# A change to a kernel

A Trainium2 kernel in raw Bass. Each change is traced through the code before it is run; then its result is given, and at the end why.

## The inputs

From the reference program:

~~~python
D_MODEL = 1024
BATCH = 1
SEQ = 256
DEPTH = 2
D_MIX = D_MODEL
RET_HEADS = 4
RET_HEAD_DIM = 128
RET_WIDTH = RET_HEADS * RET_HEAD_DIM
RET_CHUNK = 128
GDN_HEADS = 4
GDN_HEAD_DIM = 128
GDN_WIDTH = GDN_HEADS * GDN_HEAD_DIM
GDN_CHUNK = 64
CONV_K = 5
D_FF = 2816
MEM_LEN = 256
XATTN_HEADS = 4
XATTN_HEAD_DIM = D_MODEL // XATTN_HEADS
ROPE_BASE = 10000.0
NORM_EPS = 1e-6
N_SUBLAYERS = 4
IN_COLS = 4 * RET_WIDTH + 4 * GDN_WIDTH + 4 * GDN_HEADS
IN_SPLITS = (RET_WIDTH, 2 * RET_WIDTH, 3 * RET_WIDTH, 4 * RET_WIDTH,
             4 * RET_WIDTH + 3 * GDN_WIDTH, 4 * RET_WIDTH + 4 * GDN_WIDTH,
             4 * RET_WIDTH + 4 * GDN_WIDTH + 2 * GDN_HEADS)
DEPTH_2 = 1
CHUNK = 64
D_MIX_2 = D_MODEL
N_GROUPS = 4
GW = D_MIX_2 // N_GROUPS
HEAD_DIM = 64
N_HEADS_GROUP = GW // HEAD_DIM
ATTN_LEFT_CHUNKS = 8
N_BAND = ATTN_LEFT_CHUNKS + 1
REL_CLIP = 256
ATTN_SCALE = HEAD_DIM ** -0.5
NEG_INF = -1e30
RWKV_W_RANK = 32
RWKV_A_RANK = 32
RWKV_G_RANK = 64
LRU_CONV = 4
def setup_inputs(seed=0):
    out = dict(first_inputs(seed))
    for name, value in second_inputs(seed + 1).items():
        if name != "x":
            out[name + "_2"] = value
    return out
def setup_inputs(seed=0):
    import zlib
    import numpy as np
    out = dict(_drawn_inputs(seed))
    spreads = {}
    factors = {'gdn_norm': 3.545,
     'norm_mix_post_2': 2.952,
     'norm_mlp_pre_2': 2.791,
     'norm_mlp_post_2': 3.252,
     'attn_rel_bias_2': 5.705,
     'hgrn_norm_2': 5.191,
     'rwkv_w2_2': 4.658,
     'rwkv_a0_2': 5.795,
     'rwkv_ln_w_2': 5.56,
     'rwkv_ln_b_2': 25.096,
     'lru_conv_b_2': 28.24,
     'lru_wa_2': 139.944,
     'lru_ba_2': 200.0,
     'lru_bx_2': 200.0,
     'lru_wx_2': 34.208,
     'lru_lambda_2': 25.224,
     'lru_conv_w_2': 8.0}
    for name, (base, spread) in spreads.items():
        noise = np.random.default_rng([zlib.crc32(name.encode()), seed]).standard_normal(out[name].shape)
        drawn = base * np.exp(spread * noise) if base else spread * noise
        out[name] = __import__('jax').numpy.asarray(drawn.astype(out[name].dtype))
    for name, factor in factors.items():
        out[name] = (out[name] * factor).astype(out[name].dtype)
    return out
~~~

## The kernel

This version passes the check below. Parts that the changes do not touch are left out, as marked.

~~~python
from contextlib import ExitStack
import numpy as np
import concourse.bass as bass
from concourse import mybir
F32 = mybir.dt.float32
F32R = mybir.dt.float32r
I32 = mybir.dt.int32
ALU = mybir.AluOpType
ACT = mybir.ActivationFunctionType
AXX = mybir.AxisListType.X
MUL, ADD, SUB, MAX, MIN = ALU.mult, ALU.add, ALU.subtract, ALU.max, ALU.min
P = 128
TOK = 256
NT = TOK // P
D = 1024
KD = D // P
DEPTH = 2
D_FF = 2816
HEADS = 4
# ... lines 20 to 23 left out
NSLOT = 5
LEVELS = (1, 2, 4, 8, 16, 32, 64)
class Queue:
    def __init__(self, sem):
        self.sem, self.count, self.steps, self.seen = sem, 0, [], {}
    def wait(self, marks):
        for sem, value in marks:
            if self.seen.get(sem.name, 0) < value:
                self.seen[sem.name] = value
                self.steps.append(lambda e, s=sem, v=value: e.wait_ge(s, v))
    def do(self, after, *instructions):
        self.wait(after)
        self.steps += [lambda e, f=f: f() for f in instructions[:-1]]
        self.steps.append(lambda e, f=instructions[-1]: f().then_inc(self.sem, 1))
        self.count += 1
        return (self.sem, self.count)
    def last(self):
        return [(self.sem, self.count)] if self.count else []
    def dma(self, after, sem, total, dst, src):
        self.wait(after)
        self.steps.append(lambda e: e.dma_start(dst, src).then_inc(sem, 16))
        return (sem, total)
# ... lines 46 to 79 left out
def build(nc, a, out, dbg=None):
    _, const_at = shape_constants()
    with ExitStack() as ctx:
        def sb(name, shape, dt=F32):
            return ctx.enter_context(nc.sbuf_tensor(name, shape, dt))
# ... lines 85 to 87 left out
        V, S, G, T = nc.vector, nc.scalar, nc.gpsimd, nc.tensor
        psum = ctx.enter_context(nc.psum_tensor("psum", [P, 8, 512], F32))
        ring = sb("weight_ring", [P, NSLOT, SLAB])
        slot_landed = [sem(f"slab_landed{s}") for s in range(NSLOT)]
        slot_loads = [0] * NSLOT
        slot_free = [[] for _ in range(NSLOT)]
        x = sb("x", [P, NT, D])
        xnT = sb("xnT", [P, KD, TOK])
        memkT = sb("memkT", [P, KD, TOK])
        memv = sb("memv", [P, NT, D])
        mixT = xnT
        consts = sb("consts", [P, max(e for _, e in const_at.values())])
        gains = sb("gains", [P, 96])
        taps = sb("taps", [P, 120])
        vecs = sb("vecs", [P, 48])
        post_w = sb("post_w", [P, 1, D])
# ... lines 104 to 109 stand in the diff
        ARENA = 27648
        arena_base = (nc.sbuf_usable_end - 4 * ARENA) // 32 * 32
        arena = nc.alloc_sbuf_tensor_at("arena", [P, ARENA], F32, offset=arena_base)
        NHL = 4
        w_hl = nc.alloc_sbuf_tensor_at("w_hi_lo", [P, NHL, 2, SLAB], F32R, offset=arena_base + 4 * (ARENA - 4096 * NHL))
        x_hl = nc.alloc_sbuf_tensor_at("x_hi_lo", [P, 2, KD, TOK], F32R, offset=arena_base + 4 * (ARENA - 4096 * NHL - 4096))
        NH = 3
        h_hl = nc.alloc_sbuf_tensor_at("h_hi_lo", [P, NH, 2, 2, TOK], F32R, offset=arena_base + 4 * (ARENA - 4096 * NHL - 4096 - 1024 * NH))
        hl_free = [[] for _ in range(NHL)]
        stage_scratch = arena[:, 0:NT * D].rearrange("p (t n) -> p t n", t=NT)
        arena_at, keep_tail = [0], [False]
        tail_2k = arena[:, ARENA - 2048:ARENA]
        memT = tail_2k.rearrange("p (k t) -> p k t", k=KD)
        def carve(*shape):
            n = int(np.prod(shape))
            assert arena_at[0] + n <= ARENA, (arena_at, n)
            v = arena[:, arena_at[0]:arena_at[0] + n]
            arena_at[0] += n
            assert arena_at[0] <= ARENA - (2048 if keep_tail[0] else 0), arena_at
            names = "abcd"[:len(shape)]
            if len(shape) == 1:
                return v
            return v.rearrange(f"p ({' '.join(names)}) -> p {' '.join(names)}",
                               **{names[k]: shape[k] for k in range(1, len(shape))})
        def C(name):
            lo, hi = const_at[name]
# ... lines 136 to 140 left out
        def stage_start(held):
            for q in (pe, dve, act, pool):
                q.wait(held)
            arena_at[0] = 0
        def V_(after, *f):
            return dve.do(after, *f)
        load_sems = {}
        def load(dst, src, after=(), group="setup"):
# ... lines 149 to 153 left out
        bank_free = [[] for _ in range(8)]
# ... lines 155 to 171 left out
        def mm(o, l, r, start=True, stop=True):
            return lambda: T.matmul(o, l, r, start=start, stop=stop)
        def tr(o, i):
            k = i.partition_size()
            b = i.base_partition()
            return lambda: T.transpose(o, i, ident[b:b + k, 0:k])
        def project_T(w, c0, srcT, after, banks=(4, 5, 6, 7)):
            s, wv, landed = slab(*columns(w, c0))
            b, free = take(banks)
            ops = [mm(psum[:, b, 256 * j:256 * j + 256], wv[:, k, P * j:P * j + P], srcT[:, k, :],
                      k == 0, k == KD - 1) for j in range(2) for k in range(KD)]
            m = pe.do([landed] + free + after, *ops)
            slot_free[s] = [m]
            return b, psum[:, b, :].rearrange("p (j t) -> p j t", j=2), m
        def project_N(w, c0, srcT, after, n=256, banks=(4, 5, 6, 7)):
            s, wv, landed = slab(*columns(w, c0, n))
            b, free = take(banks)
            ops = [mm(psum[:, b, n * t:n * t + n], srcT[:, k, P * t:P * t + P], wv[:, k, :],
                      k == 0, k == KD - 1) for t in range(NT) for k in range(KD)]
            m = pe.do([landed] + free + after, *ops)
            slot_free[s] = [m]
            return b, psum[:, b, 0:2 * n].rearrange("p (t n) -> p t n", t=2), m
# ... lines 194 to 207 stand in the diff
        cuts = [0]
        class SplitStream:
            def __init__(self, sources, following=None):
                self.sources, self.cut, self.used, self.following = sources, [], 0, following
# ... lines 212 to 214 left out
            def ahead(self, n):
                while len(self.cut) < min(self.used + n, len(self.sources)):
                    n_cut = len(self.cut)
                    s, view, landed = self.loaded[n_cut] if n_cut < len(self.loaded) else slab(*self.sources[n_cut])
                    k = cuts[0] % NHL
                    cuts[0] += 1
                    m = split(ring[:, s, :], w_hl[:, k, 0, :], w_hl[:, k, 1, :], [landed] + hl_free[k])
                    slot_free[s] = [m]
                    n_cols = self.sources[len(self.cut)][2]
                    self.cut.append((k, [w_hl[:, k, i, :].rearrange("p (k n) -> p k n", n=n_cols) for i in range(2)], m))
                over = self.used + n - len(self.sources)
                if over > 0 and self.following:
                    self.following.ahead(over)
            def next(self):
                self.used += 1
                return self.cut[self.used - 1]
# ... lines 231 to 246 left out
        def split_out(stream, lhs, first, after):
            k_, w, m = stream.next()
            free = [m_ for b in range(4) for m_ in bank_free[b]] if first else []
            m = pe.do([m] + free + after, *[op for t in range(NT) for n in range(2) for op in out_products(w, lhs, t, n, first, False)])
            hl_free[k_] = [m]
            return m
# ... lines 253 to 273 left out
        bank_free[4] = [gains_set]
        for q in (pe, act, pool, dve):
            q.wait([first, gains_set, half_set])
        vec_at = {}
# ... lines 278 to 281 left out
        def late_loads():
# ... lines 283 to 292 left out
            vec_at["end"] = r
# ... lines 294 to 298 left out
        def late_setup(landed):
            for q in (pe, dve, act, pool):
                q.wait([landed])
            n = vec_at["end"]
            b, free = take()
            t0 = pe.do(free, tr(psum[:, b, 0:120], late_staging[0:120, 0, :]), tr(psum[:, b, 256:256 + n], late_staging[0:n, 1, :]))
# ... lines 305 to 311 stand in the diff
        def inverse_root(dst, src, after, scale, eps=EPS, gain=1.0):
            p, n = dst.shape
            m = V_(after, lambda: V.tensor_scalar(dst, src, scale / gain ** 2, eps / gain ** 2, MUL, ADD))
            return pool.do([m], lambda: G.tensor_tensor(dst, dst, minus_half[0:p, 0:n], ALU.pow))
        def normed_rows(src, scaled, t, after):
            m = act.do(after, lambda: S.activation(scaled[:, t, :], src[:, t, :], ACT.Square, accum_out=ssq[:, t:t + 1]))
            root = inverse_root(inv_rms[:, t:t + 1], ssq[:, t:t + 1], [m], 1.0 / D)
            return root
        def normed_columns(src, scaled, dstT, gain_at, t, root, split_too, banks, held):
            marks = []
            for g in range(2):
                half = slice(512 * g, 512 * g + 512)
                m = act.do([root], lambda half=half: S.mul(scaled[:, t, half], src[:, t, half], inv_rms[:, t:t + 1]))
# ... lines 325 to 333 left out
                marks.append((g, piece, mv))
            ready = []
            for g, piece, mv in marks:
                if split_too:
                    hi, lo = (x_hl[:, i, 4 * g:4 * g + 4, P * t:P * t + P] for i in range(2))
                    mh = act.do([mv] + held, lambda hi=hi, piece=piece: S.copy(hi, piece))
                    mv = V_([mh], lambda hi=hi, lo=lo, piece=piece: V.tensor_tensor(lo, piece, hi.bitcast(F32), SUB))
                ready.append(mv)
            return ready
        def norm_T(src, dstT, gain_at, scaled, after, split_too=False, banks=(4, 5, 6, 7)):
# ... lines 344 to 349 stand in the diff
            MAGIC = 12582912.0
            m = V_([], lambda: V.tensor_copy(ang, posi[:, :]))
            m = V_([m], lambda: V.tensor_scalar(ang, ang, C("freq"), None, MUL))
            for table, shift in ((sinT, 0.0), (cosT, 0.25)):
                m = V_([m], lambda s=shift: V.tensor_scalar(turns, ang, float(1 / (2 * np.pi)), s, MUL, ADD))
                m = V_([m], lambda: V.tensor_scalar(turns, turns, MAGIC, MAGIC, ADD, SUB))
# ... lines 356 to 359 left out
                m = V_([m], lambda: V.tensor_scalar(red, red, -3.1415925, None, MAX))
                act.do([m], lambda tb=table: S.activation(tb[:, :], red, ACT.Sin))
        def load_post(src, k):
            return load(post_w[:, k, :], src.partition_broadcast(P), x_marks[0] + x_marks[1], group="post_gain")
        normed = [None]
        def residual(done, wmark, half, following_norm, held=()):
# ... lines 366 to 373 left out
            def add(t, root):
                ma = V_([root, wmark], lambda: V.scalar_tensor_tensor(sc[t][:, 0], h[t][:, 0], inv_rms[:, t:t + 1], w[:, 0], MUL, MUL))
                mp = pool.do([ma], lambda: G.tensor_tensor(x[:, t, 0:512], x[:, t, 0:512], stage_scratch[:, t, 0:512], ADD))
                mb = V_([], lambda: V.scalar_tensor_tensor(sc[t][:, 1], h[t][:, 1], inv_rms[:, t:t + 1], w[:, 1], MUL, MUL))
# ... lines 378 to 404 left out
        def ffn(stream, post_src, following_norm, aside=None):
# ... lines 406 to 410 left out
            ready = normed[0]
            h_ready, h_read, h32_read = [None] * n_groups, [[] for _ in range(NH)], [[], []]
            half_of = lambda g: (lambda h, j: h_hl[:, g % NH, h, j, :])
            for i in range(n_groups):
# ... lines 415 to 436 left out
                if i == 0:
                    wmark = load_post(post_src, 0)
# ... lines 439 to 442 left out
                else:
                    g = i - 1
                    done = split_out_last(stream, [half_of(g), half_of(i)], [[h_ready[g]], [h_ready[i]]])
# ... lines 446 to 450 left out
        def inverses(systems, size, per, masks, levels, fill, LM, W, taken, banks):
# ... lines 452 to 460 left out
            for n in range(len(levels)):
# ... lines 462 to 482 left out
                for s, st in enumerate(state):
                    b2, b2v, free2 = bank()
                    m2 = pe.do([st["w"]] + free2 + st["x"], *[mm(b2v[:, h, :], st["X"][:, h, :], W[0:p, s, h, :]) for h in range(per)])
                    st["w_read"] = [m2]
                    if not last:
                        b1, b1v, free1 = bank()
                        m1 = pe.do(free1, *[mm(b1v[:, h, :], W[0:p, s, h, :], st["X"][:, h, :]) for h in range(per)])
# ... lines 490 to 503 left out
        def mixer(l, following):
            stage_start(held)
            w = a["w_in"][l]
            W = 512
            BANKS = (2, 3, 4, 5, 6, 7)
# ... lines 509 to 604 left out
            L, X, XT = carve(4, 4, P), carve(4, 4, P), carve(4, 4, P)
# ... lines 606 to 656 left out
            def rotary(i):
# ... lines 658 to 661 left out
                ms = V_([m] + ret["pt"][i % 2], lambda: V.tensor_tensor(rot_s, pv, sinT[:, :].unsqueeze(1).to_broadcast([P, 2, TOK]), MUL))
# ... lines 663 to 666 left out
            def retain(h):
                gf, gb = lg[:, 8 * l + h:8 * l + h + 1], lg[:, 8 * l + 4 + h:8 * l + 5 + h]
                dh, PT = decay[h % 2], pt_ring[h % 2].rearrange("p a b -> p (a b)")
# ... lines 670 to 786 left out
            done = project_out(a["w_out"][l], mixT, mixed)
# ... lines 788 to 792 left out
        def to_T(src, dstT, after, tiles=range(KD)):
            marks = []
            tiles = list(tiles)
            for t in range(NT):
                for g in range(0, len(tiles), 4):
                    n = min(4, len(tiles) - g)
                    b, free = take()
                    m = pe.do(after + free, *[tr(psum[:, b, P * j:P * j + P], src[:, t, P * (g + j):P * (g + j + 1)]) for j in range(n)])
# ... lines 801 to 803 left out
                    marks.append(m)
            return marks
        def cross_sources(l):
            return [columns(a["xattn_q"][l], 256 * i) for i in range(4)] + [rows(a["xattn_o"][l], 2 * i) for i in range(4)]
        def cross(l, stream):
            stage_start(held)
            stream.ahead(4)
# ... lines 811 to 855 stand in the diff
            held[:] = everything()
            residual(done, wmark, 1.0, (32 * l + 24, True))
        def mlp_sources():
# ... lines 859 to 885 left out
        def mixer2(following):
# ... lines 887 to 892 left out
            A0, H0, R0, U0 = 0, 768, 1792, 2688
            ready = normed[0][0] + normed[0][1]
            colT = lambda c0: project_T(w, c0, xnT, ready, banks=WORK8)
            colN = lambda c0: project_N(w, c0, xnT, ready, banks=WORK8)
            def kept(job, dst, fn=None, after=(), **kw):
                b, pv, m = job
                if fn is None:
                    m = act.do([m] + list(after), lambda: S.copy(dst, pv))
                else:
                    m = act.do([m] + list(after), lambda: S.activation(dst, pv, fn, **kw))
                bank_free[b] = [m]
                return m
            def half_sums(src, after):
# ... lines 906 to 911 stand in the diff
            pm = []
            for i in range(3):
                pm.append(kept(colT(R0 + 256 * i), pc[:, 2 * i:2 * i + 2, 1:TOK + 1]))
            s, wv, landed = slab(*columns(w, R0 + 768, P))
            b, free = take(WORK8)
            m = pe.do([landed] + free + ready, *[mm(psum[:, b, 0:256], wv[:, k, :], xnT[:, k, :], k == 0, k == KD - 1) for k in range(KD)])
            slot_free[s] = [m]
# ... lines 919 to 924 stand in the diff
            for h in range(4):
                load(reach[:, h, :], bass.AP(rb.tensor, h * 513 + 1, [[1, P], [1, 384]]), group="small2")
            lora = carve(256)
            load(lora[0:32, :], a["rwkv_w2_2"][0], group="small2")
            load(lora[32:64, :], a["rwkv_a2_2"][0], group="small2")
            load(lora[64:128, :], a["rwkv_g2_2"][0], group="small2")
            gate_w = carve(2, 2, P)
            zm = pool.do([], lambda: G.memset(gate_w, 0.0))
            for k, name in enumerate(("lru_wa_2", "lru_wx_2")):
                for n in range(4):
                    small2 = load(gate_w[64 * (n % 2):64 * (n % 2) + 64, k, n // 2, 64 * (n % 2):64 * (n % 2) + 64],
                                  a[name][0, n], [zm], group="small2")
            wmark = load_post(a["norm_mix_post_2"][0], 0)
            m = V_(pm + [zc], lambda: V.tensor_tensor(xs, pc[:, :, 0:TOK], pc[:, :, 1:TOK + 1], SUB))
            xm = V_([m], *[lambda k=k: V.scalar_tensor_tensor(xs[:, k, :], xs[:, k, :], vec("rwkv_mu_2", k), pc[:, k, 1:TOK + 1], MUL, ADD)
# ... lines 940 to 951 stand in the diff
            bank_free[b] = [m]
            lwm = V_([m], lambda: V.tensor_scalar(lw, lw, -float(np.exp(-0.5)), None, MUL))
            (b, ml) = banks3[1]
            am = act.do([ml], *[lambda j=j, b=b: S.activation(aT[:, j, :], psum[:, b, 256 * j:256 * j + 256], ACT.Sigmoid, bias=vec("rwkv_a0_2", j)) for j in range(2)])
            bank_free[b] = [am]
# ... lines 957 to 974 stand in the diff
            e1 = act.do([cm], lambda: S.activation(ecum, cum, ACT.Exp))
            e2 = act.do([cm], lambda: S.activation(eneg, cum, ACT.Exp, scale=-1.0))
            e3 = act.do([m], lambda: S.activation(eprev, eprev, ACT.Exp))
            alpha, betaT, khat, rhat = eprev, carve(2, TOK), carve(2, TOK), carve(2, TOK)
            alm = pool.do([e3, kkm], lambda: G.tensor_tensor(alpha, eprev, kk, MUL))
            m = pool.do([kkm, am, e2], lambda: G.tensor_tensor(betaT, kk, aT, MUL))
            btm = pool.do([m], lambda: G.tensor_tensor(betaT, betaT, eneg, MUL))
            khm = pool.do([k2m, e2], lambda: G.tensor_tensor(khat, k2, eneg, MUL))
            rhm = pool.do([e1, xm], lambda: G.tensor_tensor(rhat, rT, ecum, MUL))
            natb, natk, natv = carve(4, 256), carve(4, 256), carve(4, 256)
            natm = []
            for src, dst, dep, sign in ((betaT, natb, btm, -1.0), (khat, natk, khm, 1.0), (vT, natv, xm, 1.0)):
# ... lines 987 to 997 left out
            for s2 in range(2):
                for key, left, right, dst, mask in (("L", alpha, betaT, Lr, None), ("A", khat, alpha, Ak, "before"),
                                                    ("B", betaT, rhat, Rb, "upto"), ("K", khat, rhat, Rk, "upto")):
                    for e in range(2):
# ... lines 1002 to 1008 left out
                        if mask is None:
                            m = act.do([m], lambda o=o, bv=bv: S.copy(o, bv))
                        else:
                            m = V_([m], lambda o=o, bv=bv, mask=mask: V.tensor_tensor(
                                o, bv, C(mask)[0:64, 0:64].unsqueeze(1).to_broadcast([64, 4, 64]), MUL))
                        bank_free[b] = [m]
# ... lines 1015 to 1032 stand in the diff
                ops = [mm(psum[:, b, 0:128], qa[hb:hb + 64, j, 0:128], ka[hb:hb + 64, j, 0:128], True, False),
                       mm(psum[:, b, 0:128], C("flip"), reach[:, h, 128:256], False, True),
# ... lines 1035 to 1040 stand in the diff
                       lambda b=b: V.tensor_reduce(top[:, h, 1:2], psum[:, b, 128:384], AXX, MAX))
                m = V_([m], lambda: V.tensor_scalar(top[:, h], top[:, h], -1.0, None, MUL))
                for t, (lo_, hi_) in enumerate(((0, 128), (128, 384))):
                    m = act.do([m, xm], lambda b=b, t=t, lo_=lo_, hi_=hi_: S.activation(
                        prob[:, h].rearrange("p a b -> p (a b)")[:, lo_:hi_], psum[:, b, lo_:hi_], ACT.Exp,
# ... lines 1046 to 1055 stand in the diff
                m = V_([m, mr], *[lambda b=b, t=t: V.tensor_scalar(ya[:, t, 64 * h:64 * h + 64], psum[:, b, 64 * t:64 * t + 64],
# ... lines 1057 to 1069 stand in the diff
                                                                 vec("lru_conv_b_2", j), MUL, ADD))
# ... lines 1071 to 1140 stand in the diff
            stm = pool.do([], lambda: G.memset(ST, 0.0))
            avm = []
            for c in range(4):
                b, free = take((0, 1))
                m = pe.do(pair_m["A"] + natm + free, *[mm(psum[0:64, b, 64 * h:64 * h + 64], Ak[0:64, c // 2, 4 * (c % 2) + h, :], natv[0:64, c, 64 * h:64 * h + 64]) for h in range(4)])
                m = act.do([m] + inverted, lambda c=c, b=b: S.copy(av[0:64, c, :], psum[0:64, b, 0:256]))
# ... lines 1147 to 1201 left out
            for v in range(64 + LAG):
                if v < 64:
# ... lines 1204 to 1210 left out
                    ma = V_([mi, marks["hf"]] + a_read[k], lambda k=k, b=b: V.tensor_tensor(add_b[k], flat(kb), psum[:, b, :], MUL))
                    ms = V_([ma, fz] + s_read[k], lambda k=k: V.tensor_tensor_scan(st_b[k], flat(fb), add_b[k], 0.0, MUL, ADD))
                    a_read[k] = [ms]
                    mz = pool.do([ms, marks["hq"]] + z_read[kz], lambda k=k, kz=kz: G.tensor_tensor(z_b[kz], st_b[k], flat(qb), MUL))
# ... lines 1215 to 1231 left out
            m2 = act.do([m], lambda: S.activation(sq4, ybh, ACT.Square))
            m2 = V_([m2], lambda: V.tensor_reduce(r8, sq4, AXX, ADD))
            m2 = inverse_root(r8.rearrange("p t h -> p (t h)"), r8.rearrange("p t h -> p (t h)"), [m2], 1.0 / 64)
            m = V_([m2], lambda: V.tensor_tensor(ybh, ybh, r8.unsqueeze(3).to_broadcast([P, NT, 4, 64]), MUL))
            m = V_([m], lambda: V.tensor_tensor(yb, yb, hgn[:, :].unsqueeze(1).to_broadcast([P, NT, 256]), MUL))
            ybm = V_([m, marks["hg"]], lambda: V.tensor_tensor(yb, yb, gbn, MUL))
# ... lines 1238 to 1242 left out
            b, pv, ms = half_sums(flat(yT), [m])
# ... lines 1244 to 1246 left out
            b, pv, ms = half_sums(flat(t1), [ms])
# ... lines 1248 to 1253 left out
            ms = V_([m], *[lambda j=j: V.scalar_tensor_tensor(t1[:, j, :], rT[:, j, :], vec("rwkv_r_k_2", j), k2[:, j, :], MUL, MUL) for j in range(2)])
            b, pv, ms = half_sums(flat(t1), [ms])
            ms = V_([ms], lambda pv=pv: V.tensor_tensor(t1, pv, vT, MUL))
# ... lines 1257 to 1259 left out
            m1 = V_([marks["yd"]], lambda: V.tensor_copy(mixT[:, 6:8, :], yd))
# ... lines 1261 to 1265 left out
            done = project_out(a["w_out_2"][0], mixT, mixed)
# ... lines 1267 to 1271 left out
        def relu2_mlp(stream):
            stage_start(held)
            stream.ahead(3)
            wmark = load_post(a["norm_mlp_post_2"][0], 0)
            scaled = carve(NT, D)
            n_groups = MLP // 256
            ready = normed[0]
            h32 = carve(2, 2, TOK)
            h_ready, h_read = [None] * n_groups, [[] for _ in range(NH)]
            half_of = lambda g: (lambda h, j: h_hl[:, g % NH, h, j, :])
# ... lines 1282 to 1303 left out
        sp.wait([wm] + [(s, n) for s, n in load_sems.values()])
# ... lines 1305 to 1331 left out
~~~

## The check

Each version is built for the chip and then run in the instruction-level simulator with its race detector on. The run must end, and the outputs must be finite and agree with the reference within bounds. A version can fail by a data race, a semaphore race, a deadlock, NaN or inf, wrong values, a read of memory that it has not written, or a refusal by the build. The simulator fills memory that was never written with NaN and refuses most reads of bytes that still belong to an earlier tile. The race detector takes semaphore waits and drains, with what follows from them, as order. Queue order serves between TensorE's matmuls and transposes, except in the row-tile case below; on another engine it does not order a compute instruction's write after an earlier compute instruction's read, whatever the distance. It also counts as data races, when nothing orders them, two engines on one PSUM bank and 32-partition quadrant, reads included; two matmuls from different row tiles of one tiling mode into one bank and quadrant; and two Pool instructions in which different Q7 cores both read or both write the same 16 partitions, the cores being counted from each operand's start partition. A wait on an engine's compute instruction covers its earlier compute instructions. Most reads of SBUF or PSUM bytes last written under another tensor's name are refused, padding included.

## Change 1, to the kernel above

~~~diff
--- before.py
+++ after.py
@@ -104,6 +104,9 @@
         cosT = sb("cosT", [P, TOK])
         sinT = sb("sinT", [P, TOK])
         ssq = sb("ssq", [P, 4])
+        sp_l = sb("softplus_lambda", [P, 2])[:, :]
+        lt, lb = sb("lambda_steps", [P, 6]), sb("forget_floor", [P, 8])
+        lt, lb = (v[:, :].rearrange("p (a b) -> p a b", b=2) for v in (lt, lb))
         inv_rms = sb("inv_rms", [P, 4])
         softmax_s = sb("softmax_s", [P, 16])
         minus_half = sb("minus_half", [P, 16])
@@ -194,14 +197,14 @@
         def project_out(w, srcT, after):
             slabs = [slab(*rows(w, r0)) for r0 in range(0, KD, 2)]
             free = [m for b in range(4) for m in bank_free[b]]
-            done = []
-            for t in range(NT):
-                for i, (s, wv, landed) in enumerate(slabs):
-                    done.append(pe.do([landed] + free + after,
-                                      *[mm(psum[:, 2 * t + n, :], srcT[:, 2 * i + j, P * t:P * t + P], wv[:, j, 512 * n:512 * n + 512],
-                                           i + j == 0, 2 * i + j == KD - 1) for j in range(2) for n in range(2)]))
-                    slot_free[s] = done[-1:]
-            return [done[len(slabs) - 1], done[-1]]
+            done = {}
+            for i, t in ((0, 0), (0, 1), (1, 0), (1, 1), (2, 0), (3, 0), (2, 1), (3, 1)):
+                s, wv, landed = slabs[i]
+                done[i, t] = pe.do([landed] + free + after,
+                                   *[mm(psum[:, 2 * t + n, :], srcT[:, 2 * i + j, P * t:P * t + P], wv[:, j, 512 * n:512 * n + 512],
+                                        i + j == 0, 2 * i + j == KD - 1) for j in range(2) for n in range(2)])
+                slot_free[s] = [done[i, t]]
+            return [done[3, t] for t in range(NT)]
         def split(src, hi, lo, after):
             mh = act.do(after, lambda: S.copy(hi, src))
             return V_([mh], lambda: V.tensor_tensor(lo, src, hi.bitcast(F32), SUB))
@@ -305,7 +308,10 @@
             m = V_([t0], lambda: V.tensor_copy(taps[:, :], psum[:, b, 0:120]),
                    lambda: V.tensor_copy(vecs[:, 0:n], psum[:, b, 256:256 + n]))
             bank_free[b] = [m]
+            for q in (dve, act):
+                q.wait([m])
             rotary_tables()
+            recurrent_constants()
         def vec(name, k=0):
             c = vec_at[name] + k
             return vecs[:, c:c + 1]
@@ -344,6 +350,30 @@
             roots = [normed_rows(src, scaled, t, after[t]) for t in range(NT)]
             ready = [normed_columns(src, scaled, dstT, gain_at, t, roots[t], split_too, banks, []) for t in range(NT)]
             return [ready[0][0], ready[1][0]], [ready[0][1], ready[1][1]]
+        def recurrent_constants():
+            lam = vecs[:, vec_at["lru_lambda_2"]:vec_at["lru_lambda_2"] + 2]
+            e_, z_, q_ = lt[:, 0], lt[:, 1], lt[:, 2]
+            ml = act.do([], lambda: S.activation(e_, lam, ACT.Abs))
+            ml = act.do([ml], lambda: S.activation(e_, e_, ACT.Exp, scale=-1.0))
+            ml = V_([ml], lambda: V.tensor_scalar(z_, e_, 2.0, None, ADD))
+            ml = V_([ml], lambda: V.reciprocal(z_, z_))
+            ml = V_([ml], lambda: V.tensor_tensor(z_, z_, e_, MUL))
+            ml = V_([ml], lambda: V.tensor_tensor(q_, z_, z_, MUL))
+            ml = V_([ml], lambda: V.tensor_scalar(e_, q_, 1.0 / 17, 1.0 / 15, MUL, ADD))
+            for n in (13, 11, 9, 7, 5, 3, 1):
+                ml = V_([ml], lambda: V.tensor_tensor(e_, e_, q_, MUL))
+                ml = V_([ml], lambda n=n: V.tensor_scalar(e_, e_, 1.0 / n, None, ADD))
+            ml = V_([ml], lambda: V.tensor_tensor(z_, z_, e_, MUL))
+            ml = V_([ml], lambda: V.tensor_scalar(q_, lam, -1.0, 0.0, MUL, MAX))
+            ml = V_([ml], lambda: V.scalar_tensor_tensor(sp_l, z_, 2.0, q_, MUL, ADD))
+            lgt = vecs[:, vec_at["hgrn_lb_logits_2"]:vec_at["hgrn_lb_logits_2"] + 2]
+            m = V_([], lambda: V.tensor_tensor(lb[:, 0], lgt, lgt, SUB))
+            m = act.do([m], lambda: S.activation(lb[:, 0], lb[:, 0], ACT.Exp))
+            m = V_([m], lambda: V.reciprocal(lb[:, 1], lb[:, 0]))
+            m = V_([m], lambda: V.tensor_tensor(lb[:, 0], lb[:, 0], lb[:, 1], MUL))
+            m = V_([m], lambda: V.tensor_tensor(lb[:, 2], lb[:, 0], lb[:, 0], SUB))
+            m = V_([m], lambda: V.tensor_scalar(lb[:, 2], lb[:, 2], 0.0, None, MAX))
+            ml = V_([m], lambda: V.tensor_scalar(lb[:, 3], lb[:, 2], -1.0, 1.0, MUL, ADD))
         def rotary_tables():
             ang, turns, red = (memkT[:, k, :] for k in range(3))
             TWO_PI = (6.28125, 0.0019350051879882812, float(2 * np.pi - 6.28125 - 0.0019350051879882812))
@@ -811,45 +841,66 @@
             scaled = carve(NT, D)
             ready = normed[0]
             qT, oT = xnT, carve(KD, TOK)
-            qm = []
-            for i in range(4):
+            qm, weighed, spread, om = [], {}, {}, {}
+            def query(i):
                 b, pv, m = split_project_T(stream, ready)
-                m = act.do([m] + ready[0] + ready[1], lambda i=i, pv=pv: S.copy(qT[:, 2 * i:2 * i + 2, :], pv))
+                m = act.do([m] + ready[0] + ready[1], lambda: S.copy(qT[:, 2 * i:2 * i + 2, :], pv))
                 bank_free[b] = [m]
                 qm.append(m)
-            stream.ahead(4)
-            wmark = load_post(a["norm_post"][l, 2], 0)
             prob, PT = scaled.rearrange("p t (h m) -> p h t m", h=HEADS), carve(HEADS, NT, TOK)
             top, total = (softmax_s[:, 8 * k:8 * k + 8].rearrange("p (h t) -> p h t", h=HEADS) for k in range(2))
             scale = 256 ** -0.5
-            om = []
-            for h in range(HEADS):
+            def weigh(h):
                 b, free = take()
                 m = pe.do([qm[h]] + free, *[mm(psum[:, b, 256 * t:256 * t + 256], qT[:, 2 * h + k, P * t:P * t + P], memkT[:, 2 * h + k, :], k == 0, k == 1)
                                             for t in range(NT) for k in range(2)])
                 pv = psum[:, b, :].rearrange("p (t m) -> p t m", t=2)
-                m = V_([m], lambda h=h, pv=pv: V.tensor_reduce(top[:, h], pv, AXX, MAX))
-                m = V_([m], lambda h=h: V.tensor_scalar(top[:, h], top[:, h], -scale, None, MUL))
+                m = V_([m], lambda: V.tensor_reduce(top[:, h], pv, AXX, MAX))
+                m = V_([m], lambda: V.tensor_scalar(top[:, h], top[:, h], -scale, None, MUL))
                 for t in range(NT):
-                    m = act.do([m], lambda h=h, t=t, pv=pv: S.activation(prob[:, h, t, :], pv[:, t, :], ACT.Exp, bias=top[:, h, t:t + 1],
-                                                                        scale=scale, accum_out=total[:, h, t:t + 1]))
-                bank_free[b] = [m]
-                m = V_([m], lambda h=h: V.reciprocal(total[:, h], total[:, h]))
-                m = V_([m], *[lambda h=h, t=t: V.tensor_scalar(prob[:, h, t, :], prob[:, h, t, :], total[:, h, t:t + 1], None, MUL) for t in range(2)])
+                    m = act.do([m], lambda t=t: S.activation(prob[:, h, t, :], pv[:, t, :], ACT.Exp, bias=top[:, h, t:t + 1],
+                                                             scale=scale, accum_out=total[:, h, t:t + 1]))
+                bank_free[b] = [m]
+                m = V_([m], lambda: V.reciprocal(total[:, h], total[:, h]))
+                weighed[h] = V_([m], *[lambda t=t: V.tensor_scalar(prob[:, h, t, :], prob[:, h, t, :], total[:, h, t:t + 1], None, MUL)
+                                       for t in range(2)])
+            def turn_over(h):
                 b, free = take()
-                m = pe.do([m] + free, *[tr(psum[:, b, 256 * j + P * t:256 * j + P * t + P], prob[:, h, t, P * j:P * j + P]) for j in range(2) for t in range(2)])
-                m = V_([m], lambda h=h, b=b: V.tensor_copy(PT[:, h], psum[:, b, :].rearrange("p (j t) -> p j t", j=2)))
-                bank_free[b] = [m]
+                m = pe.do([weighed[h]] + free, *[tr(psum[:, b, 256 * j + P * t:256 * j + P * t + P], prob[:, h, t, P * j:P * j + P])
+                                                 for j in range(2) for t in range(2)])
+                spread[h] = V_([m], lambda: V.tensor_copy(PT[:, h], psum[:, b, :].rearrange("p (j t) -> p j t", j=2)))
+                bank_free[b] = [spread[h]]
+            def attend(h):
                 b, free = take()
-                m = pe.do([m] + free, *[mm(psum[:, b, 256 * e:256 * e + 256], memv[:, j, 256 * h + P * e:256 * h + P * e + P], PT[:, h, j, :], j == 0, j == 1)
-                                        for e in range(2) for j in range(2)])
-                m = act.do([m], lambda h=h, b=b: S.copy(oT[:, 2 * h:2 * h + 2, :], psum[:, b, :].rearrange("p (j t) -> p j t", j=2)))
-                bank_free[b] = [m]
-                om.append(split(oT[:, 2 * h:2 * h + 2, :], x_hl[:, 0, 2 * h:2 * h + 2, :], x_hl[:, 1, 2 * h:2 * h + 2, :], [m]))
+                m = pe.do([spread[h]] + free, *[mm(psum[:, b, 256 * e:256 * e + 256], memv[:, j, 256 * h + P * e:256 * h + P * e + P], PT[:, h, j, :], j == 0, j == 1)
+                                                for e in range(2) for j in range(2)])
+                m = act.do([m], lambda: S.copy(oT[:, 2 * h:2 * h + 2, :], psum[:, b, :].rearrange("p (j t) -> p j t", j=2)))
+                bank_free[b] = [m]
+                om[h] = split(oT[:, 2 * h:2 * h + 2, :], x_hl[:, 0, 2 * h:2 * h + 2, :], x_hl[:, 1, 2 * h:2 * h + 2, :], [m, qm[3]])
             half_of = lambda n: (lambda h, j: x_hl[:, h, 2 * n + j, :])
-            for i in range(2):
-                stream.ahead(3)
-                split_out(stream, half_of(i), i == 0, [om[i]])
+            query(0)
+            wmark = load_post(a["norm_post"][l, 2], 0)
+            query(1)
+            stream.ahead(2)
+            weigh(0)
+            query(2)
+            weigh(1)
+            stream.ahead(2)
+            turn_over(0)
+            query(3)
+            weigh(2)
+            turn_over(1)
+            attend(0)
+            weigh(3)
+            stream.ahead(2)
+            turn_over(2)
+            attend(1)
+            split_out(stream, half_of(0), True, [om[0]])
+            stream.ahead(2)
+            turn_over(3)
+            attend(2)
+            split_out(stream, half_of(1), False, [om[1]])
+            attend(3)
             stream.ahead(3)
             done = split_out_last(stream, [half_of(2), half_of(3)], [[om[2]], [om[3]]])
             stream.ahead(2)
@@ -906,6 +957,29 @@
                 b, free = take(WORK8)
                 m = pe.do(list(after) + free, mm(psum[:, b, :], C("half"), src))
                 return b, psum[:, b, :].rearrange("p (j t) -> p j t", j=2), m
+            qa, ka, va = carve(2, TOK), carve(2, TOK), carve(NT, 256)
+            marks = {}
+            def attention_in():
+                b, pv, m = colT(A0)
+                marks["q"] = act.do([m], lambda pv=pv: S.mul(qa, pv, 64 ** -0.5))
+                bank_free[b] = [marks["q"]]
+                marks["k"] = kept(colT(A0 + 256), ka)
+                marks["v"] = kept(colN(A0 + 512), va)
+            qb, fb, ib, kb = carve(2, TOK), carve(2, TOK), carve(2, TOK), carve(2, TOK)
+            gbn = carve(NT, 256)
+            def recurrence_query():
+                marks["hq"] = kept(colT(H0), qb, ACT.Silu)
+            def recurrence_gates():
+                b, pv, m = colT(H0 + 256)
+                m1 = act.do([m], lambda pv=pv: S.activation(fb, pv, ACT.Sigmoid))
+                m2 = act.do([m1], lambda pv=pv: S.activation(kb, pv, ACT.Sigmoid, scale=-1.0))
+                bank_free[b] = [m2]
+                marks["hf"] = V_([m2], *[lambda j=j: V.tensor_scalar(fb[:, j, :], fb[:, j, :], lb[:, 3, j:j + 1], lb[:, 2, j:j + 1], MUL, ADD) for j in range(2)],
+                                 *[lambda j=j: V.tensor_scalar(kb[:, j, :], kb[:, j, :], lb[:, 3, j:j + 1], None, MUL) for j in range(2)])
+            def recurrence_values():
+                marks["hi"] = kept(colT(H0 + 512), ib)
+            def recurrence_gate():
+                marks["hg"] = kept(colN(H0 + 768), gbn, ACT.Silu)
             pc = carve(7, TOK + 1)
             xs = carve(7, TOK)
             zc = pool.do([], lambda: G.memset(pc[:, :, 0:1], 0.0))
@@ -919,6 +993,7 @@
             m = act.do([m], lambda b=b: S.copy(pc[:, 6, 1:TOK + 1], psum[:, b, 0:256]))
             bank_free[b] = [m]
             pm.append(m)
+            attention_in()
             sp.wait(held)
             reach = carve(4, 384)
             rb = a["attn_rel_bias_2"]
@@ -940,12 +1015,22 @@
                            for k in (6, 2, 3, 0, 1, 4, 5)])
             rT, kT0, vT, lo = xs[:, 0:2, :], xs[:, 2:4, :], xs[:, 4:6, :], xs[:, 6, :]
             m1 = act.do([xm], lambda: S.activation(lo[64:128, :], lo[64:128, :], ACT.Sigmoid))
-            m = act.do([xm], lambda: S.activation(lo[0:32, :], lo[0:32, :], ACT.Tanh))
+            mtanh = act.do([xm], lambda: S.activation(lo[0:32, :], lo[0:32, :], ACT.Tanh))
+            kk, k2, t1 = carve(2, TOK), carve(2, TOK), carve(2, TOK)
+            flat = lambda v: v.rearrange("p j t -> p (j t)")
+            m = V_([xm], *[lambda j=j: V.tensor_scalar(kk[:, j, :], kT0[:, j, :], vec("rwkv_k_k_2", j), None, MUL) for j in range(2)])
+            m2 = V_([m], lambda: V.tensor_tensor(t1, kk, kk, MUL))
+            b, pv, m2 = half_sums(flat(t1), [m2])
+            m2 = act.do([m2], lambda pv=pv: S.activation(t1, pv, ACT.Sqrt))
+            bank_free[b] = [m2]
+            m2 = V_([m2], lambda: V.tensor_scalar(t1, t1, 1e-12, None, MAX))
+            m2 = V_([m2], lambda: V.reciprocal(t1, t1))
+            kkm = V_([m2], lambda: V.tensor_tensor(kk, kk, t1, MUL))
             lw, aT, gT = carve(2, TOK), carve(2, TOK), carve(2, TOK)
             banks3 = []
             for p0, p1 in ((0, 32), (32, 64), (64, 128)):
                 b, free = take(WORK8)
-                ml = pe.do([m, m1, small2] + free, *[mm(psum[:, b, 256 * j:256 * j + 256], lora[p0:p1, P * j:P * j + P], lo[p0:p1, :]) for j in range(2)])
+                ml = pe.do([mtanh, m1, small2] + free, *[mm(psum[:, b, 256 * j:256 * j + 256], lora[p0:p1, P * j:P * j + P], lo[p0:p1, :]) for j in range(2)])
                 banks3.append((b, ml))
             (b, ml) = banks3[0]
             m = act.do([ml], *[lambda j=j, b=b: S.activation(lw[:, j, :], psum[:, b, 256 * j:256 * j + 256], ACT.Sigmoid, bias=vec("rwkv_w0_2", j)) for j in range(2)])
@@ -957,18 +1042,11 @@
             (b, ml) = banks3[2]
             gm = act.do([ml], lambda b=b: S.copy(gT, psum[:, b, :].rearrange("p (j t) -> p j t", j=2)))
             bank_free[b] = [gm]
-            kk, k2, t1 = carve(2, TOK), carve(2, TOK), carve(2, TOK)
-            flat = lambda v: v.rearrange("p j t -> p (j t)")
-            m = V_([xm], *[lambda j=j: V.tensor_scalar(kk[:, j, :], kT0[:, j, :], vec("rwkv_k_k_2", j), None, MUL) for j in range(2)])
-            m2 = V_([m], lambda: V.tensor_tensor(t1, kk, kk, MUL))
-            b, pv, m2 = half_sums(flat(t1), [m2])
-            m2 = act.do([m2], lambda pv=pv: S.activation(t1, pv, ACT.Sqrt))
-            bank_free[b] = [m2]
-            m2 = V_([m2], lambda: V.tensor_scalar(t1, t1, 1e-12, None, MAX))
-            m2 = V_([m2], lambda: V.reciprocal(t1, t1))
-            kkm = V_([m2], lambda: V.tensor_tensor(kk, kk, t1, MUL))
+            recurrence_query()
             m = V_([am], *[lambda j=j: V.tensor_scalar(k2[:, j, :], aT[:, j, :], 1.0, vec("rwkv_k_a_2", j), SUB, MUL) for j in range(2)])
             k2m = V_([m], lambda: V.scalar_tensor_tensor(k2, k2, 1.0, kT0, ADD, MUL))
+            recurrence_gates()
+            recurrence_values()
             cum, ecum, eneg, eprev = carve(2, TOK), carve(2, TOK), carve(2, TOK), carve(2, TOK)
             cm = V_([lwm], *[lambda j=j: V.tensor_tensor_scan(cum[:, j, :], C("resets"), lw[:, j, :], 0.0, MUL, ADD) for j in range(2)])
             m = V_([cm], lambda: V.tensor_tensor(eprev, cum, lw, SUB))
@@ -1015,18 +1093,10 @@
                         if key == "B":
                             m = pool.do([m], lambda o=o: G.tensor_scalar(o, o, -1.0, None, MUL))
                         pair_m[key].append(m)
-            qa, ka, va = carve(2, TOK), carve(2, TOK), carve(NT, 256)
             prob = shaped(pc.rearrange("p a b -> p (a b)")[:, 0:1536], 4, 3)
             PTa = carve(4, 3, P)
-            ya = carve(NT, 256)
+            ya, yb = carve(NT, 256), eneg
             top, total = carve(4, 2), carve(4, 2)
-            marks = {}
-            def attention_in():
-                b, pv, m = colT(A0)
-                marks["q"] = act.do([m], lambda pv=pv: S.mul(qa, pv, 64 ** -0.5))
-                bank_free[b] = [marks["q"]]
-                marks["k"] = kept(colT(A0 + 256), ka)
-                marks["v"] = kept(colN(A0 + 512), va)
             def attention_head(h):
                 hb, j = 64 * (h % 2), h // 2
                 b, free = take(WORK8)
@@ -1035,6 +1105,7 @@
                        mm(psum[:, b, 128:384], qa[hb:hb + 64, j, 128:256], ka[hb:hb + 64, j, :], True, False),
                        mm(psum[:, b, 128:384], C("flip"), reach[:, h, 0:256], False, True)]
                 m = pe.do([marks["q"], marks["k"], small2] + free, *ops)
+                yield
                 m = V_([m], lambda b=b: V.tensor_tensor(psum[:, b, 64:128], psum[:, b, 64:128], C("barred"), ADD),
                        lambda b=b: V.tensor_tensor(psum[:, b, 320:384], psum[:, b, 320:384], C("barred"), ADD))
                 m = V_([m], lambda b=b: V.tensor_reduce(top[:, h, 0:1], psum[:, b, 0:128], AXX, MAX),
@@ -1046,10 +1117,12 @@
                         bias=top[:, h, t:t + 1], accum_out=total[:, h, t:t + 1]))
                 bank_free[b] = [m]
                 mr = V_([m], lambda: V.reciprocal(total[:, h], total[:, h]))
+                yield
                 b, free = take(WORK8)
                 m = pe.do([m] + free, *[tr(psum[:, b, P * k:P * k + P], prob[:, h, k, :]) for k in range(3)])
                 m = act.do([m], lambda b=b: S.copy(PTa[:, h], psum[:, b, 0:384].rearrange("p (a b) -> p a b", a=3)))
                 bank_free[b] = [m]
+                yield
                 b, free = take(WORK8)
                 m = pe.do([m, marks["v"]] + free, mm(psum[:, b, 0:64], PTa[:, h, 0, :], va[:, 0, 64 * h:64 * h + 64]),
                           *[mm(psum[:, b, 64:128], PTa[:, h, 1 + k, :], va[:, k, 64 * h:64 * h + 64], k == 0, k == 1) for k in range(2)])
@@ -1057,13 +1130,13 @@
                                                                   total[:, h, t:t + 1], None, MUL) for t in range(2)])
                 bank_free[b] = [m]
                 marks[("ya", h)] = m
+                yield
             xd, conv = carve(2, TOK + 3), kT0
             gr, gi, yd = (shaped(v, 2) for v in (C("ahead"), C("behind"), C("bwd")[:, 0:512]))
-            sp_l = carve(2)
-            lt = carve(3, 2)
             def lru():
                 z0 = pool.do([], lambda: G.memset(xd[:, :, 0:3], 0.0))
                 m = kept(colT(U0), xd[:, :, 3:TOK + 3])
+                yield
                 mg = kept(colT(U0 + 256), yd, ACT.Gelu_apprx_tanh)
                 for j in range(2):
                     mc = V_([m, z0, k2m], lambda j=j: V.tensor_scalar(conv[:, j, :], xd[:, j, 0:TOK], vec("lru_conv_w_2", j),
@@ -1071,70 +1144,48 @@
                     for n in range(1, 4):
                         mc = V_([mc], lambda j=j, n=n: V.scalar_tensor_tensor(conv[:, j, :], xd[:, j, n:n + TOK],
                                                                               vec("lru_conv_w_2", 2 * n + j), conv[:, j, :], MUL, ADD))
+                yield
                 for k, dst, name in ((0, gr, "lru_ba_2"), (1, gi, "lru_bx_2")):
                     b, free = take(WORK8)
                     m = pe.do([mc, small2] + free, *[mm(psum[:, b, 256 * j:256 * j + 256], gate_w[:, k, j, :], conv[:, j, :]) for j in range(2)])
                     m = act.do([m], *[lambda j=j, b=b, dst=dst, name=name: S.activation(
                         dst[:, j, :], psum[:, b, 256 * j:256 * j + 256], ACT.Sigmoid, bias=vec(name, j)) for j in range(2)])
                     bank_free[b] = [m]
-                lam = vecs[:, vec_at["lru_lambda_2"]:vec_at["lru_lambda_2"] + 2]
-                e_, z_, q_ = lt[:, 0], lt[:, 1], lt[:, 2]
-                ml = act.do([], lambda: S.activation(e_, lam, ACT.Abs))
-                ml = act.do([ml], lambda: S.activation(e_, e_, ACT.Exp, scale=-1.0))
-                ml = V_([ml], lambda: V.tensor_scalar(z_, e_, 2.0, None, ADD))
-                ml = V_([ml], lambda: V.reciprocal(z_, z_))
-                ml = V_([ml], lambda: V.tensor_tensor(z_, z_, e_, MUL))
-                ml = V_([ml], lambda: V.tensor_tensor(q_, z_, z_, MUL))
-                ml = V_([ml], lambda: V.tensor_scalar(e_, q_, 1.0 / 17, 1.0 / 15, MUL, ADD))
-                for n in (13, 11, 9, 7, 5, 3, 1):
-                    ml = V_([ml], lambda: V.tensor_tensor(e_, e_, q_, MUL))
-                    ml = V_([ml], lambda n=n: V.tensor_scalar(e_, e_, 1.0 / n, None, ADD))
-                ml = V_([ml], lambda: V.tensor_tensor(z_, z_, e_, MUL))
-                ml = V_([ml], lambda: V.tensor_scalar(q_, lam, -1.0, 0.0, MUL, MAX))
-                ml = V_([ml], lambda: V.scalar_tensor_tensor(sp_l, z_, 2.0, q_, MUL, ADD))
-                mu_ = V_([ml, m], *[lambda j=j: V.tensor_scalar(gr[:, j, :], gr[:, j, :], sp_l[:, j:j + 1], 8.0, MUL, MUL) for j in range(2)])
+                yield
+                mu_ = V_([m], *[lambda j=j: V.tensor_scalar(gr[:, j, :], gr[:, j, :], sp_l[:, j:j + 1], 8.0, MUL, MUL) for j in range(2)])
                 mi = pool.do([m, mc], lambda: G.tensor_tensor(gi, gi, conv, MUL))
                 th, aa = conv, xd[:, :, 0:TOK]
                 m1 = act.do([mu_, mi], lambda: S.activation(th, gr, ACT.Tanh))
                 m2 = act.do([mu_, mc], lambda: S.activation(aa, gr, ACT.Exp, scale=-1.0))
                 m3 = pool.do([m2], lambda: G.tensor_tensor(gr, aa, aa, MUL))
+                yield
                 m3 = V_([m3, m1], lambda: V.scalar_tensor_tensor(th, gr, 1.0, th, ADD, MUL))
                 m3 = act.do([m3], lambda: S.activation(th, th, ACT.Sqrt))
                 m3 = pool.do([m3], lambda: G.tensor_tensor(gi, gi, th, MUL))
                 m3 = V_([m3, m2], *[lambda j=j: V.tensor_tensor_scan(gr[:, j, :], aa[:, j, :], gi[:, j, :], 0.0, MUL, ADD) for j in range(2)])
                 marks["yd"] = V_([m3, mg], lambda: V.tensor_tensor(yd, yd, gr, MUL))
-            qb, fb, ib, kb = carve(2, TOK), carve(2, TOK), carve(2, TOK), carve(2, TOK)
-            gbn, yb = carve(NT, 256), eneg
-            lb = carve(4, 2)
-            def hgrn_in():
-                lgt = vecs[:, vec_at["hgrn_lb_logits_2"]:vec_at["hgrn_lb_logits_2"] + 2]
-                m = V_([], lambda: V.tensor_tensor(lb[:, 0], lgt, lgt, SUB))
-                m = act.do([m], lambda: S.activation(lb[:, 0], lb[:, 0], ACT.Exp))
-                m = V_([m], lambda: V.reciprocal(lb[:, 1], lb[:, 0]))
-                m = V_([m], lambda: V.tensor_tensor(lb[:, 0], lb[:, 0], lb[:, 1], MUL))
-                m = V_([m], lambda: V.tensor_tensor(lb[:, 2], lb[:, 0], lb[:, 0], SUB))
-                m = V_([m], lambda: V.tensor_scalar(lb[:, 2], lb[:, 2], 0.0, None, MAX))
-                ml = V_([m], lambda: V.tensor_scalar(lb[:, 3], lb[:, 2], -1.0, 1.0, MUL, ADD))
-                marks["hq"] = kept(colT(H0), qb, ACT.Silu)
-                b, pv, m = colT(H0 + 256)
-                m1 = act.do([m], lambda pv=pv: S.activation(fb, pv, ACT.Sigmoid))
-                m2 = act.do([m1], lambda pv=pv: S.activation(kb, pv, ACT.Sigmoid, scale=-1.0))
-                bank_free[b] = [m2]
-                marks["hf"] = V_([m2, ml], *[lambda j=j: V.tensor_scalar(fb[:, j, :], fb[:, j, :], lb[:, 3, j:j + 1], lb[:, 2, j:j + 1], MUL, ADD) for j in range(2)],
-                                 *[lambda j=j: V.tensor_scalar(kb[:, j, :], kb[:, j, :], lb[:, 3, j:j + 1], None, MUL) for j in range(2)])
-                marks["hi"] = kept(colT(H0 + 512), ib)
-                marks["hg"] = kept(colN(H0 + 768), gbn, ACT.Silu)
-            attention_in()
-            hgrn_in()
-            jobs = [lru] + [lambda h=h: attention_head(h) for h in range(4)]
+                yield
+            def aside():
+                real_gated, heads = lru(), [attention_head(h) for h in range(4)]
+                for h in range(4):
+                    yield next(real_gated, None)
+                    yield next(heads[h], None)
+                    if h == 0:
+                        yield recurrence_gate()
+                    yield next(heads[h - 1], None) if h else None
+                    yield next(heads[h], None)
+                for job in [real_gated] + heads:
+                    for _ in job:
+                        yield
+            steps = aside()
             def fill():
-                if jobs:
-                    jobs.pop(0)()
+                for _ in range(3):
+                    next(steps, None)
             LMr, Wr = (shaped(scaled[:, k, :], 2, 8) for k in range(2))
             xts = inverses([(Lr[0:64, s_], Xr[0:64, s_], XTr[0:64, s_], pair_m["L"][2 * s_:2 * s_ + 2]) for s_ in range(2)],
                            64, 8, ["fwd", "fwd"], LEVELS[:6], fill, LMr, Wr, [], WORK8)
-            while jobs:
-                jobs.pop(0)()
+            for _ in steps:
+                pass
             ST = cosT[:, :].rearrange("p (j n) -> p j n", j=2)
             rhs, sa, yn, av = (v.rearrange("p s n t -> p (s n t)").rearrange("p (c n) -> p c n", c=4) for v in (Lr, Xr, LMr, Wr))
             inverted = xts[0] + xts[1]
~~~

### Trace

1. Hunks in order.
 - `sp_l`, `lt`, `lb` become permanent SBUF tensors of 2, 6 and 8 floats per partition.
 - `project_out` emits its eight (slab, tile) groups in a new order into banks 0 to 3.
 - `late_setup` adds waits on `dve` and `act`, then calls the new `recurrent_constants`, which reads `vecs`.
 - `cross` becomes `query`, `weigh`, `turn_over` and `attend`, interleaved, with new `stream.ahead` counts over `w_hl` (4 slots), `x_hl` and banks 4 to 7.
 - `mixer2` carves `qa..gbn` early, projects attention and most of the recurrence earlier, moves the `kk` chain ahead of the lora products, and renames the Tanh mark `mtanh`.
 - `attention_head` and `lru` become generators, driven three steps per `fill` by `aside`.

2. `project_out`. Order: (0,0),(0,1),(1,0),(1,1),(2,0),(3,0),(2,1),(3,1).
 - Could a start flag clear another open group? Bank `2 * t + n` holds one group only, whose first matmul is i=0, j=0. The PSUM page of the Trainium skill limits a first-matmul clear to the output's own bank, so four open banks do not disturb one another.
 - `stop` falls on i=3, j=1, the last group for each t.
 - `slot_free[s]` is overwritten, ending at (0,1), (1,1), (2,1) and (3,1), each slab's later reader.
 - `done[3, 0]` follows (2,0), so returning it as tile 0's mark covers banks 0 and 1.

3. `recurrent_constants`, inputs. `vecs` is written by the DVE instruction marked `m`. Would ACT's `S.activation(e_, lam, ACT.Abs)` with an empty wait read early? `for q in (dve, act): q.wait([m])` precedes it, so no.
 - `lt` rearranges to [P,3,2] and `lb` to [P,4,2], so `lb[:, 3, j:j + 1]` is a legal [P,1] scalar.
 - In each of its two chains, every step after the first waits on its predecessor. `q_` is rewritten by `tensor_scalar(q_, lam, ...)` after a wait on the last `z_` product, which covers the earlier readers of `q_`.

4. The removed waits. `marks["hf"]` used to wait for `ml`, and `mu_` also did. Now `V_([m2], ...)` reads `lb` with only an ACT mark listed, and the VectorE page says a same-engine read after write is not safe by itself.
 - Before it, `k2m = V_([m], ...)` made the DVE queue wait on the DVE mark `m`, a count far past the constants. A wait on an engine's later compute instruction covers its earlier compute instructions, so the `lb` read is ordered.
 - The same wait precedes `mu_`, which reads `sp_l`.

5. `cross`, the split slots. After `ahead(4)`, items 0 to 3 are cut.
 - After query 1, used=2, so `ahead(2)` asks for 4 and cuts nothing.
 - After query 2, used=3 and item 4 is cut, into the slot of item 0; query 0 has been emitted.
 - After query 3, the next `ahead(2)` cuts item 5 over item 1.
 - `split_out` uses item 4; `ahead(2)` asks for 7 and cuts item 6 over item 2. The second uses item 5; `ahead(3)` cuts item 7 over item 3, and asks the following stream for one, over item 4.
 - The `hl_free` write inside `split_project_T` is left out; `split_out` prints its own. Every overwritten slot has its reader emitted first, and `next` always finds its cut.

6. `cross`, banks and data. The body of `take` is left out. Each helper sets `bank_free[b]` before returning, so no bank is handed out with a stale mark, whichever the rotation.
 - Does `attend(0)` overwrite `x_hl` while a query still reads it? The split waits `[m, qm[3]]`. `qm[3]` is the ACT copy after query 3's matmuls, and the DVE half waits for the ACT half, so all four query reads are done.
 - `weigh(h)` uses only `qm[h]`, emitted earlier for h=0..3; `spread[h]` precedes `attend(h)`, and `om[0..3]` precede their `split_out` calls.
 - `prob` shares the normalisation scratch; `qm[0]` waited for `ready[0] + ready[1]`, so those transposes have finished.
 - Closures hold per-call names, and the loops bind `t=t`.

7. Early `load_post`. It waits for `x_marks[0] + x_marks[1]`, all emitted in the previous residual, so the earlier point cannot overwrite gains still being read and cannot wait on anything later.

8. `mixer2`, early projections. `qa`, `ka`, `va`, `qb`, `fb`, `ib`, `kb`, `gbn` are distinct carves, and the arena total falls by 16 floats. The three new permanent tensors total 64 bytes before padding; the full SBUF sum cannot be formed here.
 - `kk` and `t1` are carved before use; `t1` is squared by DVE, read by PE, then overwritten by ACT after the PE mark, so each reuse is ordered.
 - The lora products wait `[mtanh, m1, small2]`; reassigning `m` to a DVE mark loses nothing.
 - `k2m` still precedes `conv`, which reuses `kT0`, through `[m, z0, k2m]`.

9. Generators and banks. `attention_head` now yields after its score matmuls, before `bank_free[b]` is set. Can another `take(WORK8)` hand out that bank with an old mark?
 - Fill 1: `lru` part 1, head 0 scores, gate. Fill 2: nothing, head 0 softmax, `lru` part 2. Fill 3: head 1 scores, head 0 transposes, head 1 softmax.
 - Fill 4: `lru` part 3, head 2 scores, head 1 transposes. Fill 5: head 2 softmax, `lru` part 4, head 3 scores. Fill 6: head 2 transposes, head 3 softmax, `lru` part 5.
 - A bank stays pending from fill 1 to 2, 4 to 5 and 5 to 6. The printed part of `inverses` takes two banks per system per level; at least one more for `W` seems likely, thus six for two systems.
 - If `take` rotates over eight banks, the takes after the pending one are at most 1+6, 1+6 and 6+1: at most seven each time, which is short of reuse. The bodies of `take`, `WORK8` and the placing of `fill` are left out, so this closes only on that count.

10. Generators, data. `prob`, `PTa`, `top` and `total` are indexed by h, so interleaved heads do not share bytes. Generator locals `m`, `b`, `mr` survive the yields.
 - `lru` overwrites `C("ahead")`, `C("behind")` and `C("bwd")`; the inversion is passed `["fwd", "fwd"]`, and the old first job overwrote them at the same fill.
 - `recurrence_gate` runs in fill 1, so `marks["hg"]` exists before `ybm`; by the end of the final `for _ in steps` all heads and `lru` have run, so `marks["yd"]` and all `("ya", h)` are set.
 - Every mark waited on is emitted earlier in program order, so no cycle arises.

11. Weighing. No printed line shows an unordered access, a wrong index or an unwritten read. The riskiest new access is the score bank held across a fill, closed by the take count of step 9 under a rotation that is not printed; a PSUM race there would be the first failure. The dropped `ml` wait is closed by the DVE wait in `k2m`, and the `x_hl` overwrite by `[m, qm[3]]`. The forecast is a pass.

Verdict before the run: it passes the check (chance of passing: 77 in 100).

### Result

The version passed the check.

## Why change 1 passed

A near version failed with a data race:

~~~text
RaceCondition: Single-core race (core 0)
READ(arena_49) without proper synchronization with prior op WRITE(arena_49) which is Activation instruction #666, but this READ is only synchronized with Activation instructions through #665.
Prior Instruction I-16076 : ACT Activation out=[dt.float32@arena_49_set+9479:[[27648, 32], [1, 256]]] in=[dt.float32@arena_49_set+9479:[[27648, 32], [1, 256]], 0, 1, 0] func=ActivationFunctionType.Tanh  update:S[act_steps]++1
[cut]
~~~

From that version to this one:

~~~diff
--- before.py
+++ after.py
@@ -1016,5 +1016,5 @@
             rT, kT0, vT, lo = xs[:, 0:2, :], xs[:, 2:4, :], xs[:, 4:6, :], xs[:, 6, :]
             m1 = act.do([xm], lambda: S.activation(lo[64:128, :], lo[64:128, :], ACT.Sigmoid))
-            m = act.do([xm], lambda: S.activation(lo[0:32, :], lo[0:32, :], ACT.Tanh))
+            mtanh = act.do([xm], lambda: S.activation(lo[0:32, :], lo[0:32, :], ACT.Tanh))
             kk, k2, t1 = carve(2, TOK), carve(2, TOK), carve(2, TOK)
             flat = lambda v: v.rearrange("p j t -> p (j t)")
@@ -1031,5 +1031,5 @@
             for p0, p1 in ((0, 32), (32, 64), (64, 128)):
                 b, free = take(WORK8)
-                ml = pe.do([m, m1, small2] + free, *[mm(psum[:, b, 256 * j:256 * j + 256], lora[p0:p1, P * j:P * j + P], lo[p0:p1, :]) for j in range(2)])
+                ml = pe.do([mtanh, m1, small2] + free, *[mm(psum[:, b, 256 * j:256 * j + 256], lora[p0:p1, P * j:P * j + P], lo[p0:p1, :]) for j in range(2)])
                 banks3.append((b, ml))
             (b, ml) = banks3[0]
~~~

The near version raced on the low-rank input `lo = xs[:, 6, :]`. ACT applies Sigmoid to `lo[64:128, :]` (mark `m1`), then Tanh to `lo[0:32, :]`; PE reads both as `lo[p0:p1, :]`. The change moves the `kk` chain between the Tanh and those matmuls, and that chain rebinds `m` to a VectorE mark.

This version names the Tanh mark `mtanh` and waits on `[mtanh, m1, small2]`, so PE waits for both activations. In the kernel before change 1, `[m, m1, small2]` was enough: the `kk` chain came later, so `m` was still the Tanh mark.

The near version kept `m = act.do(... ACT.Tanh)` and `[m, m1, small2]` around the moved chain. `m` was then `V_([xm], ...)`, which depends on `xm`, not on the Tanh. The highest ACT mark left was `m1`. The message says so: the write is a Tanh, ACT instruction #666, and the READ is synchronized only through #665, which is `m1`. It does not name the reader; likely the first lora matmul, with `p0, p1 = 0, 32`.

The deciding rule, that a read on another engine needs a wait reaching the producing instruction, is in the check and the message. The Trainium skill's overview agrees: engines run in parallel and synchronize only through semaphores.

On a chip. No chip run of this version is shown, and a pass in the simulator leaves that open.

The trace in hindsight. The decisive step is 8, which quotes `[mtanh, m1, small2]` and notes that rebinding `m` "loses nothing". It does not say that the old name would have lost the Tanh.

Step 10 is false in "the old first job overwrote them at the same fill". The old `lru` ran whole in fill 1; now `C("bwd")` is written in fill 2 and `C("ahead")` and `C("behind")` in fill 4. The later writes did no harm.

Step 9 rests on left-out `take`, `WORK8` and `fill` placing, and guesses the third bank per system. Step 7 rests on left-out residual lines for `x_marks`. The run reports no race from either, which settles both doubts for the simulator; the count of at most seven takes itself stays unconfirmed.

To carry over. When a block that assigns a reused mark variable is moved between a producer and its consumer, check which instruction each name in the consumer's wait list now denotes, and that the highest mark per engine still covers every producer.
